# A change to a kernel

A Trainium2 kernel in Tile for eight cores. Each change is traced through the code before it is run; then its result is given, and at the end why.

## The inputs

From the reference program:

~~~python
D_MODEL = 2048
BATCH = 1
SEQ = 512
DEPTH = 2
GRID_W = 64
CTX_LEN = 256
HEAD_DIM = 128
Q_BLOCK = 128
ROPE_BASE = 10000.0
EPS = 1e-6
NEG_INF = -1e30
A_HEADS = 8
A_QK_DIM = 64
A_V_DIM = 128
B_HEADS = 8
B_KV_HEADS = 2
WINDOW = 128
NBAND = (WINDOW + Q_BLOCK - 1) // Q_BLOCK
PAD = NBAND * Q_BLOCK
BAND = (2 * NBAND + 1) * Q_BLOCK
C_HEADS = 8
C_KV_HEADS = 2
D_HEADS = 8
D_Q_RANK = 512
D_KV_RANK = 256
D_NOPE = 128
D_ROPE = 64
D_V = 128
A_Q = A_HEADS * 2 * A_QK_DIM
A_K = A_HEADS * 2 * A_QK_DIM
A_V = A_HEADS * A_V_DIM
A_IN = A_Q + A_K + A_V
B_Q = B_HEADS * HEAD_DIM
B_K = B_KV_HEADS * HEAD_DIM
B_V = B_KV_HEADS * HEAD_DIM
B_IN = B_Q + B_K + B_V
C_Q = C_HEADS * HEAD_DIM
C_K = C_KV_HEADS * HEAD_DIM
C_V = C_KV_HEADS * HEAD_DIM
C_IN = C_Q + C_K + C_V
D_IN = D_Q_RANK + D_KV_RANK + D_ROPE
MIX_WIDTH = A_HEADS * A_V_DIM + B_HEADS * HEAD_DIM
EVEN_IN = A_IN + B_IN + MIX_WIDTH
ODD_IN = C_IN + D_IN + MIX_WIDTH
N_EVEN = (DEPTH + 1) // 2
N_ODD = DEPTH // 2
def setup_float32(seed: int = 0) -> dict:
    key = jax.random.key(0)
    ks = jax.random.split(key, 23)
    n = lambda k, shape, s: jax.random.normal(k, shape, jnp.float32) * s
    gain = lambda k, shape: 1.0 + 0.02 * jax.random.normal(k, shape, jnp.float32)
    return {
        "x": n(ks[0], (BATCH, SEQ, D_MODEL), 1.0),
        "c": n(ks[1], (BATCH, D_MODEL), 1.0),
        "ctx": n(ks[2], (BATCH, CTX_LEN, D_MODEL), 1.0),
        "c_ctx": n(ks[3], (D_MODEL,), 1.0),
        "w_mod": n(ks[4], (DEPTH, D_MODEL, 3 * D_MODEL), 0.5 * D_MODEL ** -0.5),
        "b_mod": n(ks[5], (DEPTH, 3 * D_MODEL), 0.01),
        "norm_g": gain(ks[6], (DEPTH, D_MODEL)),
        "w_o": n(ks[7], (DEPTH, MIX_WIDTH, D_MODEL), MIX_WIDTH ** -0.5),
        "final_g": gain(ks[8], (D_MODEL,)),
        "e_w_in": n(ks[9], (N_EVEN, D_MODEL, EVEN_IN), D_MODEL ** -0.5),
        "a_lam_q1": n(ks[10], (N_EVEN, A_QK_DIM), 0.1),
        "a_lam_k1": n(ks[11], (N_EVEN, A_QK_DIM), 0.1),
        "a_lam_q2": n(ks[12], (N_EVEN, A_QK_DIM), 0.1),
        "a_lam_k2": n(ks[13], (N_EVEN, A_QK_DIM), 0.1),
        "a_sub_g": gain(ks[14], (N_EVEN, A_V_DIM)),
        "b_sink": n(ks[15], (N_EVEN, B_HEADS), 1.0),
        "o_w_in": n(ks[16], (N_ODD, D_MODEL, ODD_IN), D_MODEL ** -0.5),
        "c_q_g": gain(ks[17], (N_ODD, HEAD_DIM)),
        "c_k_g": gain(ks[18], (N_ODD, HEAD_DIM)),
        "d_q_a_g": gain(ks[19], (N_ODD, D_Q_RANK)),
        "d_kv_a_g": gain(ks[20], (N_ODD, D_KV_RANK)),
        "d_w_q_b": n(ks[21], (N_ODD, D_Q_RANK, D_HEADS * (D_NOPE + D_ROPE)), D_Q_RANK ** -0.5),
        "d_w_kv_b": n(ks[22], (N_ODD, D_KV_RANK, D_HEADS * (D_NOPE + D_V)), D_KV_RANK ** -0.5),
    }
def setup_float32(seed=0):
    import zlib
    import numpy as np
    out = dict(_drawn_inputs(seed))
    spreads = {}
    factors = {'b_mod': 8.0,
     'norm_g': 8.0,
     'final_g': 23.87,
     'a_lam_q1': 8.0,
     'a_lam_k1': 3.508,
     'a_lam_q2': 200.0,
     'a_lam_k2': 3.92,
     'a_sub_g': 8.0,
     'b_sink': 8.0,
     'c_q_g': 8.0,
     'c_k_g': 8.0,
     'd_q_a_g': 8.0,
     'd_kv_a_g': 8.0,
     'd_w_q_b': 5.155}
    for name, (base, spread) in spreads.items():
        noise = np.random.default_rng([zlib.crc32(name.encode()), seed]).standard_normal(out[name].shape)
        drawn = base * np.exp(spread * noise) if base else spread * noise
        out[name] = __import__('jax').numpy.asarray(drawn.astype(out[name].dtype))
    for name, factor in factors.items():
        out[name] = (out[name] * factor).astype(out[name].dtype)
    return out
def setup_inputs():
    return {k: jnp.asarray(v).astype(jnp.bfloat16) for k, v in setup_float32(0).items()}
~~~

## The kernel

This version passes the check below. Parts that the changes do not touch are left out, as marked.

~~~python
import math
import ml_dtypes
import numpy as np
import concourse.tile as tile
from concourse import bass, mybir
F32 = mybir.dt.float32
BF = mybir.dt.bfloat16
HF = mybir.dt.float16
ACT = mybir.ActivationFunctionType
ALU = mybir.AluOpType
AX = mybir.AxisListType
EPS = 1e-6
GROUPS = [list(range(8))]
MASKED = -1e30
def input_shard_spec():
    cores = ("core_a", "core_b", "hbm")
    return {
        "x": (None, None, cores),
        "ctx": (None, None, cores),
        "w_o": (None, None, cores),
        "norm_g": (None, cores),
        "final_g": (cores,),
    }
def _bc(a, d, n):
    shape = list(a.shape)
    shape[d] = n
    return a.broadcast_to(shape)
def _angles(dim):
    rows = 512 // 64
    row = np.repeat(np.arange(rows), 64).astype(np.float32)
    col = np.tile(np.arange(64), rows).astype(np.float32)
    n = dim // 4
    inv = (np.float32(10000.0) ** (-np.arange(n, dtype=np.float32) / np.float32(n))).astype(np.float32)
    ang = np.concatenate([row[:, None] * inv[None], col[:, None] * inv[None]], axis=-1)
    return np.cos(ang).astype(np.float32), np.sin(ang).astype(np.float32)
# ... lines 36 to 56 left out
def kernel(tc, ins, outs):
# ... lines 58 to 66 left out
    ident_d = nc.inline_tensor(np.eye(128, dtype=np.float32).astype(bf), "ident")
# ... lines 68 to 77 left out
    with ExitStack() as es:
# ... lines 79 to 90 left out
        def order(*engines):
            manual.clear()
            manual.update(engines)
            region[0].__exit__(None, None, None)
            region[0] = tc.manual_schedule(engines={getattr(mybir.EngineType, e) for e in engines})
            region[0].__enter__()
        def scores():
            return psc.tile([128, 1024], F32, name="sc")
        def pj():
            return ppj.tile([128, 1024], F32, name="pj")
        def tps(dt=HF):
            return ptp.tile([128, 1024], dt, name="tps")
        def ops():
            return po.tile([128, 512], F32, name="ops")
        loads = []
        wait_load = mybir.DependencyInfo(mybir.DependencyClass.Sync, mybir.DependencyReason.DATA)
        def kslices(dst, src):
            return nc.sync.dma_start(out=dst, in_=src.rearrange("(k p) n -> p k n", p=128))
        def load_after(i, prev):
            tc.add_manual_dep(i.ins, prev.ins.name, wait_load, reason="pace")
        def paced(dst, src):
            nk, n = dst.shape[1], dst.shape[2]
            step = nk if nk * n <= 1024 else max(2, 2048 // n)
            for k in range(0, nk, step):
                e = min(nk, k + step)
                i = kslices(dst[:, k:e, :], src[128 * k:128 * e, :])
                if len(loads) > 1:
                    tc.add_manual_dep(i.ins, loads[-2].ins.name, wait_load, reason="pace")
                loads.append(i)
        class Filler:
            def __init__(self):
                self.gens = []
                self.post = []
                self.clock = 0.0
                self.done = 0
            def add(self, *gens):
                self.gens.extend(gens)
            def later(self, us, fn):
                self.post.append([self.clock + us, fn])
            def spend(self, us):
                self.clock += us
                for p in list(self.post):
                    if p[0] <= self.clock:
                        self.post.remove(p)
                        p[1]()
            def step(self):
                try:
                    self.spend(next(self.gens[0]))
                except StopIteration:
                    self.gens.pop(0)
                    self.done += 1
            def run(self, us):
                end = self.clock + us
                while self.clock < end and self.gens:
                    self.step()
                self.spend(max(0.0, end - self.clock))
            def until(self, n):
                while self.done < n:
                    self.step()
            def drain(self):
                while self.gens:
                    self.step()
                while self.post:
                    self.spend(0.5)
        cvec = cp.tile([128, 2, 16], BF, name="cvec")
        nc.scalar.dma_start(out=cvec[:, 0, :], in_=ins["c"][0].rearrange("(p k) -> p k", k=16))
        nc.scalar.dma_start(out=cvec[:, 1, :], in_=ins["c_ctx"][:].rearrange("(p k) -> p k", k=16))
        identb = cp.tile([128, 128], BF, name="identb")
        nc.scalar.dma_start(out=identb[:], in_=ident_d[:])
        vrow = ap.tile([106, 128], BF, name="kvs")
# ... lines 161 to 164 left out
        def load_wm(name, parts):
            t = wp.tile([128, 16, len(parts), 256], BF, name=name)
            for i, (l, sec) in enumerate(parts):
                nc.sync.dma_start(
                    out=t[:, :, i, :],
                    in_=ins["w_mod"][l][:, bass.ds(psp * 256 + 2048 * sec, 256)].rearrange("(p k) n -> p k n", k=16))
            return t
        xnat = ap.tile([128, 6, 256], BF, name="xnat")
# ... lines 173 to 176 left out
        W0a = wp.tile([128, 16, 4, 128], BF, name="t4")
        def load_a(s):
            return kslices(W0a[:, :, s, :], w0[:, bass.ds(psp * 128 + 1024 * s, 128)])
        load_a(2)
        ident = cp.tile([128, 128], HF, name="ident")
        nc.vector.tensor_copy(ident[:], identb[:])
        identf = cp.tile([128, 128], F32, name="identf")
        nc.vector.tensor_copy(identf[:], identb[:])
        onesb = cp.tile([128, 1], HF, name="onesb")
        nc.vector.memset(onesb[:], 1.0)
        onesf = cp.tile([128, 128], F32, name="onesf")
        nc.vector.memset(onesf[:], 1.0)
        mhalf = cp.tile([128, 8], F32, name="mhalf")
        nc.vector.memset(mhalf[:], -0.5)
        def rsqrt(dst, src):
            n = src.shape[1]
            nc.gpsimd.tensor_tensor(out=dst, in0=src, in1=mhalf[0:src.shape[0], 0:n], op=ALU.pow)
        def block(outs_, n, stream=None):
            return tc.collective(replica_groups=GROUPS, shared_outs=outs_, sems=n, stream=stream)
        def bcast(cc, i, dst, src, pat="R p f -> S p R f"):
            inc = cc.remote_dma_broadcast_einops(dst, src, remote_sem=cc.sems[i], repeat=pat)
            cc.wait_inc(cc.sems[i], inc, acquire=[dst])
        def allgather(dst, src, stream=None):
            with block([dst], 1, stream) as cc:
                bcast(cc, 0, dst, src)
        cth = cp.tile([128, 2, 16], F32, name="cth")
# ... lines 203 to 205 left out
        cs = cp.tile([128, 16, 2, 2], HF, name="cs")
# ... lines 207 to 209 left out
        vT = cp.tile([128, 106], F32, name="vT")
        bm = cp.tile([128, 6, 2], F32, name="bm")
        def load_vT():
            t_ = tps(BF)
            nc.tensor.transpose(t_[:, 0:106], vrow[:], identb[0:106, 0:106])
            nc.vector.tensor_copy(vT[:], t_[:, 0:106])
            nc.vector.tensor_copy(bm[:], vT[:, 0:96].rearrange("p (a j) -> p a j", j=16)[:, :, bass.ds(pdve * 2, 2)])
        modT = cp.tile([128, 12, 2], F32, name="modT")
        def mod_mm(ps, c0, wm, i, t):
            for k in range(16):
                nc.tensor.matmul(ps[:, c0:c0 + 4], lhsT=wm[:, k, i, 128 * t:128 * t + 128],
                                 rhs=cs[:, k].rearrange("p h v -> p (h v)"), start=(k == 0), stop=(k == 15))
        def mod_fin(ps, c0, j):
            m = sp.tile([128, 4], F32, name="mod_s")
            nc.vector.tensor_copy(m[:], ps[:, c0:c0 + 4])
            nc.vector.scalar_tensor_tensor(out=modT[:, j, :], in0=m[:, 0:2], scalar=bm[:, (j // 6) * 3 + j % 3, (j // 3) % 2:(j // 3) % 2 + 1], in1=m[:, 2:4],
                                           op0=ALU.add, op1=ALU.add)
        acol = cp.tile([128, 2, 2, 2], F32, name="acol")
        def mod_cols(l, t):
            nc.vector.tensor_scalar(acol[:, l, t, :], modT[:, l * 6 + t * 3 + 1, :], 1.0,
                                    vT[:, 96 + 2 * l + t:97 + 2 * l + t], op0=ALU.add, op1=ALU.mult)
        xT = ap.tile([128, 2, 768], F32, name="xT")
        sq = ap.tile([128, 2, 768], HF, name="sq")
# ... lines 233 to 238 left out
        def stats_send(cc, i, got, n, first=0):
            ps = scores()
            for d0 in range(0, n, 512):
                d1 = min(n, d0 + 512)
                for t in range(2):
                    nc.tensor.matmul(ps[0:1, d0:d1], lhsT=onesb[:], rhs=sq[:, t, first + d0:first + d1], start=(t == 0),
                                     stop=(t == 1))
            row = tp.tile([1, 768], F32, name="gth", bufs=1)
            nc.scalar.copy(row[:, 0:n], ps[0:1, 0:n])
            bcast(cc, i, got[:, 0:n], row[:, 0:n], "R v f -> S (R v) f")
        def stats_got():
            return tp.tile([8, 768], F32, name="rowg", bufs=1)
        def stats_rstd(got, n):
            ps = ops()
            for j in range(n // 128):
                nc.tensor.matmul(ps[:, j:j + 1], lhsT=got[:, 128 * j:128 * j + 128], rhs=onesf[0:8, 0:1],
                                 start=True, stop=True)
            m = sp.tile([128, 8], F32, name="rs_m")
            nc.vector.tensor_scalar(m[:, 0:n // 128], ps[:, 0:n // 128], 256.0 / 2048, EPS, op0=ALU.mult, op1=ALU.add)
            r = sp.tile([128, 8], F32, name="rs_r")
            rsqrt(r[:, 0:n // 128], m[:, 0:n // 128])
            return r
        rb = ap.tile([128, 768], F32, name="rb")
        oc = cp.tile([98, 96], F32, name="oc")
        lh2 = cp.tile([98, 96], F32, name="lh2")
        def rstd_diag(got, n):
            r = stats_rstd(got, n)
            dg = tp.tile([128, 6, 128], F32, name="u")
            nb = n // 128
            nc.vector.tensor_tensor(out=dg[:, 0:nb], in0=_bc(identf[:].unsqueeze(1), 1, nb),
                                    in1=_bc(r[:, 0:nb].unsqueeze(2), 2, 128), op=ALU.mult)
            return dg
        def rstd_bcast(dg, n):
            ps = pj()
            for j in range(n // 128):
                nc.tensor.matmul(ps[:, 128 * j:128 * j + 128], lhsT=onesf[:], rhs=dg[:, j, :], start=True, stop=True)
            nc.scalar.copy(rb[:, 0:n], ps[:, 0:n])
        def own_lh2(dst, got):
            gown = tp.tile([8, 96], F32, name="gown", bufs=1)
            nc.vector.tensor_copy(gown[:, 0:64], got[:, bass.ds(pdve * 64, 64)])
            nc.vector.tensor_copy(gown[:, 64:96], got[:, bass.ds(pdve * 32 + 512, 32)])
            ps = ops()
            nc.tensor.matmul(ps[0:96, 0:1], lhsT=gown[:], rhs=onesf[0:8, 0:1], start=True, stop=True)
            m = sp.tile([98, 1], F32, name="own_m")
            nc.vector.tensor_scalar(m[0:96, :], ps[0:96, 0:1], 256.0 / 2048, EPS, op0=ALU.mult, op1=ALU.add)
            ro = sp.tile([98, 1], F32, name="own_r")
            nc.gpsimd.memset(ro[96:98, :], 1.0)
            rsqrt(ro[0:96, :], m[0:96, :])
            return nc.vector.tensor_scalar(dst, oc[:], ro[:], None, op0=ALU.mult)
        def new_hs(name):
            return ap.tile([128, 2, 770], HF, name=name)
        def put_h(hs, l, t, shift):
            h_last[0] = nc.vector.tensor_scalar(hs[:, t, 0:512], xT[:, t, 0:512], acol[:, l, t, 0:1], None, op0=ALU.mult)
            nc.scalar.activation(hs[:, t, 512:768], xT[:, t, 512:768], ACT.Copy, scale=acol[:, l, t, 1:2])
            shift()
            nc.gpsimd.tensor_copy(hs[:, t, 768:770], modT[:, l * 6 + t * 3, :])
        h_last = [None]
        def put_lo(lo, hs, l, t):
            for v, (a, b) in enumerate([(0, 512), (512, 768)]):
                nc.vector.scalar_tensor_tensor(out=lo[:, t, a:b], in0=xT[:, t, a:b], scalar=acol[:, l, t, v:v + 1],
                                               in1=hs[:, t, a:b], op0=ALU.mult, op1=ALU.subtract)
            nc.gpsimd.tensor_tensor(out=lo[:, t, 768:770], in0=modT[:, l * 6 + t * 3, :], in1=hs[:, t, 768:770],
                                    op=ALU.subtract)
# ... lines 302 to 305 left out
        hgs = [ap.tile([128, 8, 770], HF, name="big%d" % t) for t in range(2)]
        hlo = wp.tile([128, 2, 8, 770], HF, name="lo")
# ... lines 308 to 323 left out
        HI = [hgs[0][:], hgs[1][:]]
        LO = [hlo[:, 0], hlo[:, 1]]
        perm = cp.tile([128, 2, 128], F32, name="perm")
        nc.sync.dma_start(out=perm[:], in_=perm_d[:].rearrange("p (t n) -> p t n", t=2))
        townt = cp.tile([96, 192], F32, name="townt")
        nc.sync.dma_start(out=townt[:], in_=own_d[bass.ds(psp * 96, 96), :])
        nc.sync.dma_start(out=oc[:], in_=oc_d[:])
        lamv = cp.tile([128, 4, 64], BF, name="lamv")
        for i, nm in enumerate(["a_lam_q1", "a_lam_k1", "a_lam_q2", "a_lam_k2"]):
            nc.sync.dma_start(out=lamv[:, i, :], in_=_bc(ins[nm][0:1, :], 0, 128))
        sinkb = cp.tile([128, 1], BF, name="sinkb")
        nc.sync.dma_start(out=sinkb[:], in_=_bc(ins["b_sink"][0:1, bass.ds(psp, 1)], 0, 128))
        subg = cp.tile([128, 1], BF, name="subg")
        nc.sync.dma_start(out=subg[:], in_=ins["a_sub_g"][0].rearrange("(p o) -> p o", o=1))
        mask = cp.tile([128, 256], BF, name="mask")
        nc.sync.dma_start(out=mask[:], in_=mask_d[:])
        gqb = cp.tile([128, 1], BF, name="gqb")
        nc.sync.dma_start(out=gqb[:], in_=ins["c_q_g"][0].rearrange("(p o) -> p o", o=1))
        gk = cp.tile([96, 128], BF, name="gk")
        nc.sync.dma_start(out=gk[:], in_=_bc(ins["c_k_g"][0:1, :], 0, 96))
        fg = cp.tile([128, 256], BF, name="fg")
        nc.sync.dma_start(out=fg[:], in_=_bc(ins["final_g"][:].rearrange("(o n) -> o n", o=1), 0, 128))
        load_after(load_a(0), h_last[0])
        tabT = cp.tile([128, 4, 512], F32, name="tabT")
# ... lines 348 to 350 left out
        later = [(0, 2), (1, 2), (1, 0), (1, 1)]
        wml = [load_wm("t1", [later[0]])]
        W0g = wp.tile([128, 16, 2, 128], BF, name="t6")
# ... lines 354 to 357 left out
        W0v = wp.tile([128, 16, 256], BF, name="wo0")
        kslices(W0v[:], w0[:, 4352:4608])
        W0k = wp.tile([128, 16, 256], BF, name="t1")
# ... lines 361 to 363 left out
        def rope(dst, src, cos, sin, g, h):
            p = src.shape[0]
            ta = tp.tile([128, 256], F32, name="ropea", bufs=1)
            tb = tp.tile([128, 256], F32, name="ropeb", bufs=1)
            va = ta[0:p, 0:g * 2 * h].rearrange("p (g t f) -> p g t f", g=g, t=2)
            vb = tb[0:p, 0:g * 2 * h].rearrange("p (g t f) -> p g t f", g=g, t=2)
            nc.vector.tensor_tensor(out=va, in0=src,
                                    in1=_bc(_bc(cos.unsqueeze(1).unsqueeze(1), 1, g), 2, 2), op=ALU.mult)
            sb = _bc(sin.unsqueeze(1), 1, g)
            nc.vector.scalar_tensor_tensor(out=vb[:, :, 0, :], in0=src[:, :, 1, :], scalar=-1.0, in1=sb,
                                           op0=ALU.mult, op1=ALU.mult)
            nc.vector.tensor_tensor(out=vb[:, :, 1, :], in0=src[:, :, 0, :], in1=sb, op=ALU.mult)
            nc.gpsimd.tensor_tensor(out=dst, in0=va, in1=vb, op=ALU.add)
        def rope_mm(src, kind, p=128, ps=None, lhsT=None):
            ps = ops() if ps is None else ps
            nc.tensor.matmul(ps[0:p, :], lhsT=perm[0:p, kind, 0:p] if lhsT is None else lhsT, rhs=src, start=True, stop=True)
            return ps
        def ropeT(dst, src, ps, kind, p=128, scale=1.0, gain=None):
            qc = tp.tile([128, 512], F32, name="rqc", bufs=1)
            qs = tp.tile([128, 512], F32, name="rqs", bufs=1)
            nc.vector.scalar_tensor_tensor(out=qc[0:p, :], in0=src, scalar=scale if gain is None else gain,
                                           in1=tabT[0:p, 2 * kind, :],
                                           op0=ALU.mult, op1=ALU.mult)
            nc.vector.scalar_tensor_tensor(out=qs[0:p, :], in0=ps[0:p, :], scalar=scale, in1=tabT[0:p, 2 * kind + 1, :],
                                           op0=ALU.mult, op1=ALU.mult)
            nc.gpsimd.tensor_tensor(out=dst, in0=qc[0:p, :], in1=qs[0:p, :], op=ALU.add)
        def project(s, parts, W, n):
            last = len(parts) - 1
            for i, h in enumerate(parts):
                for R in range(8):
                    a, z, k = (i == 0 and R == 0), (i == last and R == 7), 2 * R + i % 2
                    nc.tensor.matmul(s[:, 0:512], lhsT=W(k), rhs=h[:, R, 0:512], start=a, stop=z)
                    if n > 512:
                        nc.tensor.matmul(s[:, 512:n + 2], lhsT=W(k), rhs=h[:, R, 512:n + 2], start=a, stop=z)
                    else:
                        nc.tensor.matmul(s[:, 512:514], lhsT=W(k), rhs=h[:, R, 512:514], start=a, stop=z)
                    yield 0.4 if n > 512 else 0.28
        def denorm(s, n):
            bcols = sp.tile([128, 2], F32, name="bc")
            nc.vector.tensor_copy(bcols[:], s[:, n:n + 2])
            u = tp.tile([128, 768], F32, name="u")
            nc.vector.tensor_tensor(out=u[:, 0:n], in0=s[:, 0:n], in1=rb[:, 0:n], op=ALU.mult)
            nc.scalar.activation(u[:, 0:512], u[:, 0:512], ACT.Identity, bias=bcols[:, 0:1])
            if n > 512:
                nc.vector.tensor_scalar(u[:, 512:n], u[:, 512:n], bcols[:, 1:2], None, op0=ALU.add)
            return u
        fill = Filler()
        qkT = ap.tile([128, 3, 2, 768], HF, name="qkT")
        vA = ap.tile([128, 6, 128], HF, name="vA")
        gT = ap.tile([128, 2, 768], HF, name="gT")
        SB = 128 ** -0.5
        def gen_v():
            s = scores()
            yield from project(s, HI, lambda k: W0a[:, k, 2, :], 768)
            u = denorm(s, 768)
            raw = tp.tile([128, 768], HF, name="raw", bufs=1)
            nc.scalar.copy(raw[:], u[:])
            def post():
                t_ = tps()
                for j in range(6):
                    nc.tensor.transpose(t_[:, 128 * j:128 * j + 128], raw[:, 128 * j:128 * j + 128], ident[:])
                nc.scalar.copy(vA[:], t_[:, 0:768].rearrange("p (j n) -> p j n", n=128))
            fill.later(3.2, post)
        def gen_qk(pool, w, slot, kind, scale):
            s = pool()
            yield from project(s, HI + LO, lambda k: W0a[:, k, w, :], 768)
            u = denorm(s, 768)
            def post():
                ropeT(u[:, 0:512], u[:, 0:512], rope_mm(u[:, 0:512], kind), kind, scale=scale)
                nc.gpsimd.tensor_scalar(u[:, 512:768], u[:, 512:768], scale, None, op0=ALU.mult)
                nc.scalar.copy(qkT[:, slot, 0, :], u[:])
                nc.vector.tensor_tensor(out=qkT[:, slot, 1, :], in0=u[:], in1=qkT[:, slot, 0, :], op=ALU.subtract)
            fill.later(2.6, post)
        def gen_gate(W, h, hg, n, pool=pj):
            s = pool()
            yield from project(s, hg, lambda k: W[:, k, h, :], n)
            u = denorm(s, n)
            th = tp.tile([128, 768], HF, name="gth", bufs=1)
            nc.scalar.activation(th[:, 0:n], u[:, 0:n], ACT.Tanh, scale=0.5)
            nc.vector.scalar_tensor_tensor(out=gT[:, h, 0:n], in0=th[:, 0:n], scalar=1.0, in1=u[:, 0:n],
                                           op0=ALU.add, op1=ALU.mult)
        after = mybir.DependencyInfo(mybir.DependencyClass.NoSync, mybir.DependencyReason.DATA)
        def hold(i, prev, engine):
            if prev is not None and engine not in manual:
                tc.add_manual_dep(i.ins, prev.ins.name, after, reason="order")
        def own_slices(parts, name, prev=None):
            o = ap.tile([128, 2, 8, 98], HF, name=name)
            for t in range(2):
                for d, w, src in ((0, 64, bass.ds(pdve * 64, 64)), (64, 32, bass.ds(pdve * 32 + 512, 32)),
                                  (96, 2, slice(768, 770))):
                    i = nc.vector.tensor_copy(o[:, t, :, d:d + w], parts[t][:, :, src])
                    hold(i, prev, "DVE")
            return o
        kvg_t = []
        def gen_mod(i):
            l, sec = later[i]
            ps = ops()
            for t in range(2):
                mod_mm(ps, 4 * t, wml[i], 0, t)
            for t in range(2):
                mod_fin(ps, 4 * t, l * 6 + t * 3 + sec)
            if i == 3:
                for t in range(2):
                    mod_cols(1, t)
            yield 1.2
        def gen_own0():
# ... lines 470 to 485 left out
            ssb = tp.tile([128, 512], F32, name="rqc", bufs=1)
            nc.scalar.copy(ssb[0:98, :], s[0:98, 0:512])
            def post():
                ps = ops()
                nc.tensor.matmul(ps[0:96, :], lhsT=lh2[:], rhs=ssb[0:98, :], start=True, stop=True)
                kf = tp.tile([96, 256], F32, name="ckn", bufs=1)
                rope(kf[:].rearrange("p (g t f) -> p g t f", g=2, t=2),
                     ps[0:96, 0:256].rearrange("p (g t f) -> p g t f", g=2, t=2),
                     townt[:, 64:128], townt[:, 128:192], 2, 64)
                kvn = tp.tile([96, 768], HF, name="nat", bufs=1)
                nc.scalar.copy(kvn[:, 512:768], ps[0:96, 256:512])
                nc.scalar.copy(kvn[:, 0:256], kf[:])
                nc.vector.tensor_tensor(out=kvn[:, 256:512], in0=kf[:], in1=kvn[:, 0:256], op=ALU.subtract)
                def post2():
                    t_ = tps()
                    for j in range(6):
                        nc.tensor.transpose(t_[:, 96 * j:96 * j + 96], kvn[:, 128 * j:128 * j + 128], ident[0:96, 0:96])
                    kvs = ap.tile([128, 576], HF, name="kvs")
                    nc.scalar.copy(kvs[:], t_[:, 0:576])
                    kvg = ap.tile([128, 8, 576], HF, name="kvg")
                    kvg_t.append(kvg)
                    allgather(kvg[:], kvs[:], "kv")
                fill.later(5.5, post2)
            fill.later(1.0, post)
        ysrc = ap.tile([128, 2, 768], HF, name="hs")
        def softmax(s_view, n, sinkcol=None, scale=1.0):
            nm = sp.tile([128, 1], F32, name="nm")
# ... lines 513 to 518 left out
            P = tp.tile([128, 768], HF, name="P", bufs=3)
            sm = sp.tile([128, 1], F32, name="sm")
# ... lines 521 to 524 left out
            if sinkcol is not None:
                es_ = sp.tile([128, 1], F32, name="es_")
# ... lines 527 to 529 left out
        flip = [0]
        def evac(dst, src):
            flip[0] ^= 1
            if flip[0]:
                nc.vector.tensor_copy(dst, src)
            else:
                nc.scalar.copy(dst, src)
        def put_y(ti, h, src, scal):
            return nc.vector.scalar_tensor_tensor(out=ysrc[:, h, 128 * ti:128 * ti + 128], in0=src, scalar=scal,
                                           in1=gT[:, h, 128 * ti:128 * ti + 128], op0=ALU.mult, op1=ALU.mult)
        def A_scores(ti):
# ... lines 541 to 551 left out
            def finish():
                (P1, s1), (P2, s2) = Ps
                r1 = sp.tile([128, 1], F32, name="r1")
                nc.vector.reciprocal(r1[:], s1[:])
                nc.vector.tensor_scalar(P1[:, 0:n], P1[:, 0:n], r1[:], kap[:, 1:2], op0=ALU.mult, op1=ALU.mult)
                r2 = sp.tile([128, 1], F32, name="r2")
                nc.vector.reciprocal(r2[:], s2[:])
                nc.vector.tensor_scalar(r2[:], r2[:], kap[:, 2:3], None, op0=ALU.mult)
                nc.vector.scalar_tensor_tensor(out=P1[:, 0:n], in0=P2[:, 0:n], scalar=r2[:], in1=P1[:, 0:n],
                                               op0=ALU.mult, op1=ALU.add)
                return P1, n
            return finish
        def p_transposes(P, n, kp, t_=None):
            nk = n // kp
            t_ = t_ or tps()
            PT = tp.tile([128, 1024], HF, name="PT")
            for j0, j1 in ((0, min(4, nk)), (4, nk)):
                if j0 < j1:
                    for j in range(j0, j1):
                        nc.tensor.transpose(t_[0:kp, 128 * j:128 * j + 128], P[:, kp * j:kp * j + kp], ident[:])
                    evac(PT[0:kp, 128 * j0:128 * j1], t_[0:kp, 128 * j0:128 * j1])
            return PT, nk
        def A_values(ti, PT, nk):
            kt0 = 0 if ti < 4 else 4
            o = ops()
            for j in range(nk):
                nc.tensor.matmul(o[:, 0:128], lhsT=PT[:, 128 * j:128 * j + 128], rhs=vA[:, kt0 + j, :],
                                 start=(j == 0), stop=(j == nk - 1))
            junk = tp.tile([128, 128], HF, name="junk")
            ss = sp.tile([128, 1], F32, name="ss")
            nc.scalar.activation(junk[:], o[:, 0:128], ACT.Square, scale=0.0625, accum_out=ss[:])
            e = sp.tile([128, 1], F32, name="e")
            nc.vector.tensor_scalar(e[:], ss[:], 256.0 / 128, kap[:, 3:4], op0=ALU.mult, op1=ALU.add)
            rs = sp.tile([128, 1], F32, name="rs")
            rsqrt(rs[:], e[:])
            y = tp.tile([128, 128], HF, name="y")
            nc.vector.tensor_scalar(y[:], o[:, 0:128], rs[:], None, op0=ALU.mult)
            return y
        def A_out(ti, y):
            t2 = tps()
            nc.tensor.transpose(t2[:, 0:128], y[:], ident[:])
            return put_y(ti, 0, t2[:, 0:128], sg[:])
        v_last = [None]
        def v_out(o, PT, nk, kp, vparts):
            for j in range(nk):
                v_last[0] = nc.tensor.matmul(o, lhsT=vparts[j], rhs=PT[0:kp, 128 * j:128 * j + 128],
                                             start=(j == 0), stop=(j == nk - 1))
            return o
        head = pdve // 4
        kTB = ap.tile([128, 768], HF, name="kTB")
        kTBl = ap.tile([128, 768], HF, name="kTBl")
        vB = ap.tile([128, 6, 128], HF, name="vB")
        def B_keys():
            kvg0 = kvg_t[0][:]
            vTB = ap.tile([128, 768], HF, name="vTB")
            for dst, j0 in ((kTB, 0), (kTBl, 2), (vTB, 4)):
                for a, b, n, d in ((0, 512, 64, 0), (512, 768, 32, 64)):
                    nc.vector.tensor_copy(dst[:, a:b].rearrange("p (r n) -> p r n", n=n),
                                          kvg0[:, :, bass.ds(head * 96 + 96 * j0 + d, n)])
            t_ = tps()
            for j in range(6):
                nc.tensor.transpose(t_[:, 128 * j:128 * j + 128], vTB[:, 128 * j:128 * j + 128], ident[:])
            nc.scalar.copy(vB[:], t_[:, 0:768].rearrange("p (j n) -> p j n", n=128))
# ... lines 615 to 622 left out
        lamp = cp.tile([128, 2, 64], F32, name="lamp")
        lams = cp.tile([128, 2], F32, name="lams")
# ... lines 625 to 628 left out
        lame = cp.tile([128, 2], F32, name="lame")
        nc.scalar.activation(lame[:], lams[:], ACT.Exp)
        nlam = cp.tile([128, 1], F32, name="nlam")
        nc.vector.tensor_tensor(out=nlam[:], in0=lame[:, 1:2], in1=lame[:, 0:1], op=ALU.subtract)
        nc.vector.tensor_scalar(nlam[:], nlam[:], -0.2, None, op0=ALU.add)
        sink = cp.tile([128, 2], F32, name="sink")
        hold(nc.vector.tensor_copy(sink[:, 0:1], sinkb[:]), lh2_0, "DVE")
        hold(nc.vector.tensor_scalar(sink[:, 1:2], sinkb[:], -1.0, None, op0=ALU.mult), lh2_0, "DVE")
        kap = cp.tile([128, 4], F32, name="kap")
# ... lines 638 to 642 left out
        gqc = cp.tile([128, 1], F32, name="gqc")
        hold(nc.vector.tensor_copy(gqc[:], gqb[:]), lh2_0, "DVE")
        permg = cp.tile([128, 128], F32, name="permg")
        nc.gpsimd.tensor_scalar(permg[:], perm[:, 1, :], gqc[:], None, op0=ALU.mult)
        sg = cp.tile([128, 1], F32, name="sg")
# ... lines 648 to 653 left out
        for i, ti in enumerate(seq):
# ... lines 655 to 668 left out
        ygs = [ap.tile([128, 8, 768], HF, name="big%d" % h) for h in range(2)]
        yb = ygs[1][:].rearrange("p r n -> p (r n)").rearrange("p (c r n) -> p c r n", c=2, r=8)
        yblock = block([ygs[0][:], ygs[1][:]], 3)
        cc = yblock.__enter__()
        bcast(cc, 0, ygs[0][:], ysrc[:, 0, :])
        w1 = ins["o_w_in"][0]
        W1b = wp.tile([128, 16, 384], BF, name="t4")
        W1x = wp.tile([128, 16, 832], BF, name="lo")
# ... lines 677 to 680 left out
        wo0 = wp.tile([128, 16, 256], BF, name="wo0")
        paced(wo0[:], ins["w_o"][0])
        W1ck = wp.tile([128, 16, 256], BF, name="t1")
        paced(W1ck[:], w1[:, 1024:1280])
        def normalise(P, sm, n):
            def finish():
                r = sp.tile([128, 1], F32, name="rB")
                nc.vector.reciprocal(r[:], sm[:])
                nc.vector.tensor_scalar(P[:, 0:n], P[:, 0:n], r[:], None, op0=ALU.mult)
                return P, n
            return finish
# ... lines 692 to 714 left out
        def gen_half0(t, pool):
            so.append(pool())
            for R in range(8):
                for c in range(2):
                    hold(nc.tensor.matmul(so[t][:, 512 * c:512 * c + 384], lhsT=wo0[:, R, 128 * t:128 * t + 128],
                                          rhs=ygs[0][:, R, 384 * c:384 * c + 384], start=(R == 0), stop=False),
                         v_last[0], "PE")
                yield 0.4
        P = {0: B_scores(0), 1: B_scores(1)}
# ... lines 724 to 726 left out
        for ti in range(6):
# ... lines 728 to 743 left out
        W1g = wp.tile([128, 16, 2, 128], BF, name="t6")
        for s in range(2):
            paced(W1g[:, :, s, :], w1[:, bass.ds(psp * 128 + 2368 + 1024 * s, 128)])
        wqb = wp.tile([128, 4, 192], BF, name="wqb")
        paced(wqb[:], ins["d_w_q_b"][0][:, bass.ds(psp * 192, 192)])
        wkvb = wp.tile([128, 2, 256], BF, name="wkvb")
# ... lines 750 to 756 left out
        def half1(c):
            for t in range(2):
                for R in range(8):
                    nc.tensor.matmul(so[t][:, 512 * c:512 * c + 384], lhsT=wo0[:, 8 + R, 128 * t:128 * t + 128],
                                     rhs=yb[:, c, R, :], start=False, stop=(R == 7))
        hs = ap.tile([128, 2, 514], HF, name="kvgc")
        oslot = ap.tile([128, 8, 2, 98], HF, name="hown")
        hown = ap.tile([128, 8, 2, 98], HF, name="hown2")
        got1 = stats_got()
        HI = [ap.tile([128, 8, 514], HF, name="big%d" % t) for t in range(2)]
        with block([hown[:], got1[:], HI[0][:], HI[1][:]], 4, "h") as cc:
# ... lines 768 to 786 left out
            inc = cc.remote_dma_broadcast_einops(hown[:].rearrange("p r t n -> p r (t n)"),
                                                 oslot[:].rearrange("p s t n -> p s (t n)"),
                                                 remote_sem=cc.sems[0], rearrange="R p s f -> s p R f")
            cc.wait_inc(cc.sems[0], inc, acquire=[hown[:]])
            for t in range(2):
                nc.scalar.activation(sq[:, t, :], xT[:, t, :], ACT.Square, scale=0.0625)
# ... lines 793 to 797 left out
        HI = [h[:] for h in HI]
# ... lines 799 to 801 left out
        def own_mm(part, ts):
            ps, a, b, W = own_parts[part]
            for t in ts:
                for R in range(8):
                    nc.tensor.matmul(ps[0:98, a:b], lhsT=hown[:, R, t, :], rhs=W(2 * R + t),
                                     start=(t == R == 0), stop=(t == 1 and R == 7))
        lh2h = cp.tile([98, 96], HF, name="lh2h")
        ssb = tp.tile([98, 1344], HF, name="u")
# ... lines 810 to 816 left out
        nat = tp.tile([96, 1344], HF, name="nat", bufs=1)
        jk = tp.tile([96, 512], HF, name="gth", bufs=1)
        ckn = tp.tile([96, 256], F32, name="ckn", bufs=1)
        kvs1 = ap.tile([128, 384], HF, name="kvs")
        kvg1 = ap.tile([128, 8, 384], HF, name="kvgc")
        kvg = ap.tile([128, 8, 544], HF, name="kvg")
        nc.tensor.matmul(sB[0:96, 0:512], lhsT=lh2h[:], rhs=ssb[:, 0:512], start=True, stop=True)
        st = sp.tile([96, 2], F32, name="stk")
# ... lines 825 to 828 left out
        rst = sp.tile([96, 2], F32, name="rstk")
# ... lines 830 to 841 left out
        st = sp.tile([96, 2], F32, name="stk")
# ... lines 843 to 845 left out
        rst = sp.tile([96, 2], F32, name="rstk")
        rsqrt(rst[:], st[:])
        rope(nat[:, 1280:1344].rearrange("p (g t f) -> p g t f", g=1, t=2),
             pk[0:96, 256:320].rearrange("p (g t f) -> p g t f", g=1, t=2), townt[:, 0:32], townt[:, 32:64], 1, 32)
        nc.scalar.activation(nat[:, 0:512], pq[0:96, :], ACT.Copy, scale=rst[:, 0:1])
        nc.vector.tensor_scalar(nat[:, 512:768], pk[0:96, 0:256], rst[:, 1:2], None, op0=ALU.mult)
        def gen_cq():
            s = pj()
            yield from project(s, HI, lambda k: W1b[:, k, 0:128], 512)
            bcols = sp.tile([128, 2], F32, name="bc")
            nc.vector.tensor_copy(bcols[:], s[:, 512:514])
            u = tp.tile([128, 768], F32, name="u")
            nc.vector.tensor_tensor(out=u[:, 0:512], in0=s[:, 0:512], in1=rb[:, 0:512], op=ALU.mult)
            nc.vector.tensor_scalar(u[:, 0:512], u[:, 0:512], bcols[:, 0:1], None, op0=ALU.add)
            qsq = tp.tile([128, 512], HF, name="gth", bufs=1)
            nc.scalar.activation(qsq[:], u[:, 0:512], ACT.Square, scale=0.0625)
            def post():
                pst = ops()
                for ti in range(4):
                    nc.tensor.matmul(pst[:, ti:ti + 1], lhsT=qsq[:, 128 * ti:128 * ti + 128], rhs=onesb[:],
                                     start=True, stop=True)
                stq = sp.tile([128, 4], F32, name="stq")
                nc.vector.tensor_scalar(stq[:], pst[:, 0:4], 256.0, 128 * EPS, op0=ALU.mult, op1=ALU.add)
                ropeT(qTC, u[:, 0:512], rope_mm(u[:, 0:512], 1, lhsT=permg[:]), 1, gain=gqc[:])
                rsqrt(rq[:], stq[:])
            fill.later(2.6, post)
        rq = cp.tile([128, 4], F32, name="rq")
        q1T = ap.tile([128, 3, 768], HF, name="qkT")
        qTC, qTD, qpT = q1T[:, 0, 0:512], q1T[:, 1, 0:512], q1T[0:64, 2, 0:512]
        gT = ap.tile([128, 2, 768], HF, name="gT")
        first_gen = fill.done
        fill.add(gen_cq(), gen_gate(W1g, 0, HI, 512), gen_gate(W1g, 1, HI, 512))
        fill.run(1.1)
        t_ = tps()
        for j in range(4):
            nc.tensor.transpose(t_[:, 96 * j:96 * j + 96], nat[:, 768 + 128 * j:896 + 128 * j], ident[0:96, 0:96])
        nc.scalar.copy(kvs1[:], t_[:, 0:384])
        lat = block([kvg1[:], kvg[:]], 2, "kv")
        cc = lat.__enter__()
        bcast(cc, 0, kvg1[:], kvs1[:])
        fill.until(first_gen + 1)
        t_ = tps()
        for j in range(4):
            nc.tensor.transpose(t_[:, 64 * j:64 * j + 64], nat[0:64, 128 * j:128 * j + 128], ident[0:64, 0:64])
        for j in range(2):
            nc.tensor.transpose(t_[:, 256 + 96 * j:352 + 96 * j], nat[:, 512 + 128 * j:640 + 128 * j],
                                ident[0:96, 0:96])
        nc.tensor.transpose(t_[0:64, 448:544], nat[:, 1280:1344], ident[0:96, 0:96])
        kvs2 = ap.tile([128, 544], HF, name="kvs2")
        nc.gpsimd.memset(kvs2[64:128, 448:544], 0.0)
# ... lines 896 to 899 left out
        ysrc1 = ap.tile([128, 2, 512], HF, name="hs")
        def put_y1(ti, h, src):
            nc.vector.scalar_tensor_tensor(
                out=ysrc1[:, h, 128 * ti:128 * ti + 128], in0=src, scalar=0.5,
                in1=gT[:, h, 128 * ti:128 * ti + 128], op0=ALU.mult, op1=ALU.mult)
        def C_scores(ti):
            s = scores()
            for d0, w in ((0, 512), (512, 256)):
                nc.tensor.matmul(s[:, d0:d0 + w], lhsT=qTC[:, 128 * ti:128 * ti + 128], rhs=kTC[:, d0:d0 + w],
                                 start=True, stop=True)
            return normalise(*softmax(s[:, 0:768], 768, scale=rq[:, ti:ti + 1]), 768)
        kTC = ap.tile([128, 768], HF, name="kTB")
        vTC = ap.tile([128, 768], HF, name="vTB")
        for dst, c0 in ((kTC, 0), (vTC, 192)):
            nc.vector.tensor_copy(dst[:].rearrange("p (r n) -> p r n", n=96), kvg1[:, :, bass.ds(head * 96 + c0, 96)])
        fill.run(2.8)
        vC = ap.tile([96, 8, 128], HF, name="vA")
        t_ = tps()
        for R in range(8):
            nc.tensor.transpose(t_[0:96, 128 * R:128 * R + 128], vTC[:, 96 * R:96 * R + 96], ident[:])
        nc.scalar.copy(vC[:], t_[0:96, :].rearrange("p (j n) -> p j n", n=128))
        fill.until(first_gen + 2)
        P = {0: C_scores(0)}
        SD = 192 ** -0.5
        kTD = ap.tile([128, 8, 96], HF, name="kTD")
        vD = ap.tile([96, 8, 128], HF, name="vB")
        def gen_D():
            s = sq_ = pj()
            for j in range(4):
                hold(nc.tensor.matmul(s[:, 0:512], lhsT=wqb[:, j, 0:128], rhs=kvg[:, :, 64 * j:64 * j + 64],
                                      start=(j == 0), stop=(j == 3)), v_last[0], "PE")
            nc.vector.tensor_copy(qTD, s[:, 0:512])
            yield 1.05
            for j in range(4):
                nc.tensor.matmul(s[0:64, 512:1024], lhsT=wqb[:, j, 128:192], rhs=kvg[:, :, 64 * j:64 * j + 64],
                                 start=(j == 0), stop=(j == 3))
            praw = tp.tile([128, 768], F32, name="u")
            nc.scalar.copy(praw[0:64, 0:512], s[0:64, 512:1024])
            yield 1.05
            ropeT(qpT, praw[0:64, 0:512], rope_mm(praw[0:64, 0:512], 0, 64, sq_[:, 0:512]), 0, 64)
            yield 0.55
            s = pj()
            for hh in range(2):
                for j in range(2):
                    nc.tensor.matmul(s[:, 512 * hh:512 * hh + 384], lhsT=wkvb[:, j, 0:128],
                                     rhs=kvg[:, 4 * hh:4 * hh + 4, 256 + 96 * j:352 + 96 * j],
                                     start=(j == 0), stop=(j == 1))
            for hh in range(2):
                evac(kTD[:, 4 * hh:4 * hh + 4, :], s[:, 512 * hh:512 * hh + 384].rearrange("p (r n) -> p r n", n=96))
            yield 0.8
            s = pj()
            for R in range(8):
                for j in range(2):
                    nc.tensor.matmul(s[0:96, 128 * R:128 * R + 128], lhsT=kvg[:, R, 256 + 96 * j:352 + 96 * j],
                                     rhs=wkvb[:, j, 128:256], start=(j == 0), stop=(j == 1))
            for hh in range(2):
                evac(vD[:, 4 * hh:4 * hh + 4, :], s[0:96, 512 * hh:512 * hh + 512].rearrange("p (r n) -> p r n", n=128))
            yield 1.1
        def D_scores(ti):
            qc = slice(128 * ti, 128 * ti + 128)
            s = scores()
            for hh in range(2):
                sl = s[:, 512 * hh:512 * hh + 384]
                nc.tensor.matmul(sl, lhsT=qTD[:, qc], rhs=kTD[:, 4 * hh:4 * hh + 4, :], start=True, stop=False)
                nc.tensor.matmul(sl, lhsT=qpT[:, qc], rhs=kvg[0:64, 4 * hh:4 * hh + 4, 448:544], start=False, stop=True)
            sv = s[:].rearrange("p (a b) -> p a b", a=2)[:, :, 0:384]
            nm = sp.tile([128, 1], F32, name="nm")
            nc.vector.tensor_reduce(out=nm[:], in_=sv, axis=AX.XY, op=ALU.max, negate=True)
            nc.vector.tensor_scalar(nm[:], nm[:], SD, None, op0=ALU.mult)
            P = tp.tile([128, 768], HF, name="P", bufs=3)
            sm = sp.tile([128, 1], F32, name="sm")
            nc.scalar.activation(P[:].rearrange("p (a b) -> p a b", a=2), sv, ACT.Exp, bias=nm[:], scale=SD,
                                 accum_out=sm[:])
            return normalise(P, sm, 768)
        wo1 = wp.tile([128, 16, 256], BF, name="wo0")
        wo1_load = kslices(wo1[:], ins["w_o"][1])
        tc.add_manual_dep(wo1_load.ins, lh2_1.ins.name, wait_load, reason="pace")
        yg1 = [ap.tile([128, 8, 512], HF, name="big%d" % h) for h in range(2)]
        yb1 = yg1[1][:].rearrange("p r n -> p (r n)").rearrange("p (c r n) -> p c r n", c=2, r=8)
        got2 = stats_got()
        gotc = tp.tile([8, 256], F32, name="gown", bufs=1)
        got2 = [got2[:, 0:256], gotc[:]]
        fin = wp.tile([128, 4, 8, 256], BF, name="lo")
        last = block([yg1[0][:], yg1[1][:], got2[0], got2[1], fin[:]], 9)
        cc = last.__enter__()
        fill.add(gen_D())
        def so1(t, c):
            return so_[:, 512 * c + 256 * t:512 * c + 256 * t + 256]
        def gen_half0_1():
            for t in range(2):
                for R in range(8):
                    for c in range(2):
                        hold(nc.tensor.matmul(so1(t, c), lhsT=wo1[:, R, 128 * t:128 * t + 128],
                                              rhs=yg1[0][:, R, 256 * c:256 * c + 256], start=(t == R == 0), stop=False),
                             v_last[0], "PE")
                    yield 0.28
        steps = [(C_scores, vC, 0, t) for t in range(4)] + [(D_scores, vD, 1, t) for t in range(4)]
        P[1] = C_scores(1)
        p = P.pop(0)()
        tC = tps()
        for i, (f, v, h, ti) in enumerate(steps):
            if i == 2:
                fill.drain()
                so_ = pj()
            PT, nk = p_transposes(*p, 96, tC)
            if i < 7:
                p = P.pop(i + 1)()
            if i < 6:
                P[i + 2] = steps[i + 2][0](steps[i + 2][3])
            fill.run(2.0 if i < 4 else 1.0)
            if ti == 0:
                oC = ops()
            o = v_out(oC[:, 128 * ti:128 * ti + 128], PT, nk, 96, [v[:, R, :] for R in range(8)])
            put_y1(ti, h, o)
            if i == 3:
                bcast(cc, 0, yg1[0][:], ysrc1[:, 0, :])
            if i == 5:
                bcast(cc, 1, yb1[:, 0], ysrc1[:, 1, 0:256])
                fill.add(gen_half0_1())
        bcast(cc, 2, yb1[:, 1], ysrc1[:, 1, 256:512])
        fill.drain()
        order("SP", "Pool")
        x2 = ap.tile([128, 2, 512], F32, name="kvg")
        ob = ap.tile([128, 4, 256], BF, name="xnat")
# ... lines 1024 to 1053 left out
~~~

## The check

Each version is built for the chip and then run in the instruction-level simulator with its race detector on. The run must end, and the outputs must be finite and agree with the reference within bounds. A version can fail by a data race, a semaphore race, a deadlock, NaN or inf, wrong values, a read of memory that it has not written, or a refusal by the build. The simulator fills memory that was never written with NaN and refuses most reads of bytes that still belong to an earlier tile. Tile gives a tile its slot at its first write; tiles of one tag take their slots in the order in which the code first writes them, while other ready work may be reordered; a deadlock over slots is found when the kernel is built.

## Change 1, to the kernel above

~~~diff
--- before.py
+++ after.py
@@ -378,7 +378,7 @@
             ps = ops() if ps is None else ps
             nc.tensor.matmul(ps[0:p, :], lhsT=perm[0:p, kind, 0:p] if lhsT is None else lhsT, rhs=src, start=True, stop=True)
             return ps
-        def ropeT(dst, src, ps, kind, p=128, scale=1.0, gain=None):
+        def ropeT(dst, src, ps, kind, p=128, scale=1.0, gain=None, add=None):
             qc = tp.tile([128, 512], F32, name="rqc", bufs=1)
             qs = tp.tile([128, 512], F32, name="rqs", bufs=1)
             nc.vector.scalar_tensor_tensor(out=qc[0:p, :], in0=src, scalar=scale if gain is None else gain,
@@ -386,7 +386,7 @@
                                            op0=ALU.mult, op1=ALU.mult)
             nc.vector.scalar_tensor_tensor(out=qs[0:p, :], in0=ps[0:p, :], scalar=scale, in1=tabT[0:p, 2 * kind + 1, :],
                                            op0=ALU.mult, op1=ALU.mult)
-            nc.gpsimd.tensor_tensor(out=dst, in0=qc[0:p, :], in1=qs[0:p, :], op=ALU.add)
+            (add or nc.gpsimd).tensor_tensor(out=dst, in0=qc[0:p, :], in1=qs[0:p, :], op=ALU.add)
         def project(s, parts, W, n):
             last = len(parts) - 1
             for i, h in enumerate(parts):
@@ -565,10 +565,10 @@
             nk = n // kp
             t_ = t_ or tps()
             PT = tp.tile([128, 1024], HF, name="PT")
+            for j in range(nk):
+                nc.tensor.transpose(t_[0:kp, 128 * j:128 * j + 128], P[:, kp * j:kp * j + kp], ident[:])
             for j0, j1 in ((0, min(4, nk)), (4, nk)):
                 if j0 < j1:
-                    for j in range(j0, j1):
-                        nc.tensor.transpose(t_[0:kp, 128 * j:128 * j + 128], P[:, kp * j:kp * j + kp], ident[:])
                     evac(PT[0:kp, 128 * j0:128 * j1], t_[0:kp, 128 * j0:128 * j1])
             return PT, nk
         def A_values(ti, PT, nk):
@@ -859,22 +859,25 @@
             nc.vector.tensor_scalar(u[:, 0:512], u[:, 0:512], bcols[:, 0:1], None, op0=ALU.add)
             qsq = tp.tile([128, 512], HF, name="gth", bufs=1)
             nc.scalar.activation(qsq[:], u[:, 0:512], ACT.Square, scale=0.0625)
+            sc_ = scores()
+            def rope_():
+                ropeT(qTC, u[:, 0:512], rope_mm(u[:, 0:512], 1, ps=sc_[:, 0:512], lhsT=permg[:]), 1, gain=gqc[:],
+                      add=nc.vector)
             def post():
-                pst = ops()
                 for ti in range(4):
-                    nc.tensor.matmul(pst[:, ti:ti + 1], lhsT=qsq[:, 128 * ti:128 * ti + 128], rhs=onesb[:],
+                    nc.tensor.matmul(sc_[:, 512 + ti:513 + ti], lhsT=qsq[:, 128 * ti:128 * ti + 128], rhs=onesb[:],
                                      start=True, stop=True)
                 stq = sp.tile([128, 4], F32, name="stq")
-                nc.vector.tensor_scalar(stq[:], pst[:, 0:4], 256.0, 128 * EPS, op0=ALU.mult, op1=ALU.add)
-                ropeT(qTC, u[:, 0:512], rope_mm(u[:, 0:512], 1, lhsT=permg[:]), 1, gain=gqc[:])
+                nc.vector.tensor_scalar(stq[:], sc_[:, 512:516], 256.0, 128 * EPS, op0=ALU.mult, op1=ALU.add)
                 rsqrt(rq[:], stq[:])
-            fill.later(2.6, post)
+            fill.later(1.4, rope_)
+            fill.later(1.41, post)
         rq = cp.tile([128, 4], F32, name="rq")
         q1T = ap.tile([128, 3, 768], HF, name="qkT")
         qTC, qTD, qpT = q1T[:, 0, 0:512], q1T[:, 1, 0:512], q1T[0:64, 2, 0:512]
         gT = ap.tile([128, 2, 768], HF, name="gT")
         first_gen = fill.done
-        fill.add(gen_cq(), gen_gate(W1g, 0, HI, 512), gen_gate(W1g, 1, HI, 512))
+        fill.add(gen_cq(), gen_gate(W1g, 0, HI, 512))
         fill.run(1.1)
         t_ = tps()
         for j in range(4):
@@ -912,13 +915,13 @@
         vTC = ap.tile([128, 768], HF, name="vTB")
         for dst, c0 in ((kTC, 0), (vTC, 192)):
             nc.vector.tensor_copy(dst[:].rearrange("p (r n) -> p r n", n=96), kvg1[:, :, bass.ds(head * 96 + c0, 96)])
-        fill.run(2.8)
+        fill.run(1.0)
         vC = ap.tile([96, 8, 128], HF, name="vA")
         t_ = tps()
         for R in range(8):
             nc.tensor.transpose(t_[0:96, 128 * R:128 * R + 128], vTC[:, 96 * R:96 * R + 96], ident[:])
         nc.scalar.copy(vC[:], t_[0:96, :].rearrange("p (j n) -> p j n", n=128))
-        fill.until(first_gen + 2)
+        fill.run(0.6)
         P = {0: C_scores(0)}
         SD = 192 ** -0.5
         kTD = ap.tile([128, 8, 96], HF, name="kTD")
@@ -982,7 +985,7 @@
         fin = wp.tile([128, 4, 8, 256], BF, name="lo")
         last = block([yg1[0][:], yg1[1][:], got2[0], got2[1], fin[:]], 9)
         cc = last.__enter__()
-        fill.add(gen_D())
+        fill.add(gen_D(), gen_gate(W1g, 1, HI, 512))
         def so1(t, c):
             return so_[:, 512 * c + 256 * t:512 * c + 256 * t + 256]
         def gen_half0_1():
@@ -995,10 +998,11 @@
                     yield 0.28
         steps = [(C_scores, vC, 0, t) for t in range(4)] + [(D_scores, vD, 1, t) for t in range(4)]
         P[1] = C_scores(1)
+        fill.until(first_gen + 2)
         p = P.pop(0)()
         tC = tps()
         for i, (f, v, h, ti) in enumerate(steps):
-            if i == 2:
+            if i == 4:
                 fill.drain()
                 so_ = pj()
             PT, nk = p_transposes(*p, 96, tC)
@@ -1006,7 +1010,7 @@
                 p = P.pop(i + 1)()
             if i < 6:
                 P[i + 2] = steps[i + 2][0](steps[i + 2][3])
-            fill.run(2.0 if i < 4 else 1.0)
+            fill.run((2.1, 2.2, 2.3, 2.0)[i] if i < 4 else 1.0)
             if ti == 0:
                 oC = ops()
             o = v_out(oC[:, 128 * ti:128 * ti + 128], PT, nk, 96, [v[:, R, :] for R in range(8)])
~~~

### Trace

1. The diff, in order.
 - `ropeT`: a new `add=None` picks the engine of the last add.
 - `p_transposes`: all `nk` transposes into `t_` now come before the evacuations.
 - `gen_cq`: `pst = ops()` and the default `ops()` of `rope_mm` become one `sc_ = scores()`, with columns 0:512 for the rotation and 512:516 for the sums. The callback splits into `rope_` at 1.4 and `post` at 1.41.
 - `fill.add`: gate 1 leaves the first list.
 - `fill.run(2.8)` becomes 1.0, and `fill.until(first_gen + 2)` becomes `fill.run(0.6)`.
 - Gate 1 is queued after `gen_D()`.
 - `fill.until(first_gen + 2)` moves to after `C_scores(1)`.
 - The drain and `so_ = pj()` move from i=2 to i=4, and the run times become 2.1, 2.2, 2.3, 2.0.

2. `add=nc.vector` reads `qc` and `qs`, F32 in SBUF from partition 0, and writes `qTC`, fp16 in SBUF from partition 0. The quadrants agree, so the Trainium skill's page on VectorE gives no hang for two SBUF inputs that start in one quadrant. `qc` and `qs` are written by the two preceding VectorE instructions, and Tile supplies the wait. Other callers pass no `add` and keep `nc.gpsimd`. Legal.

3. `p_transposes` for C and D: n=768, kp=96, nk=8. Transposes j=0, 3 and 7 write columns 0:128, 384:512 and 896:1024 of `t_[0:96]`. Eight times 128 fp16 is 2048 bytes, one bank. The evacuations then take 0:512 and 512:1024, all written. For nk=2 the ranges are (0,2) and an empty one; for nk=6 they are (0,4) and (4,6), with `range(nk)` covering both. Two evacuations may fall on VectorE and ScalarE in the same bank, but Tile serializes two engines on one bank of a tensor. The next call into `tC` waits for these reads. The values are unchanged.

4. `sc_` is [128,1024] F32, two banks. `rope_mm(..., ps=sc_[:, 0:512], lhsT=permg[:])` writes bank 0 completely, and `ropeT` reads `ps[0:128, :]`, 512 columns. The four sums, each `start=True, stop=True`, write columns 512 to 515 of bank 1. As the Trainium skill's PSUM page has it, `first_mm` clears bits and not data, so column 512 survives the start of column 513, and no column accumulates later. `stq` reads exactly 512:516. Each VectorE instruction has at most one PSUM input.

5. Is the score slot free for `sc_`? Its first write is in `rope_`. The visible earlier score tiles, such as `sB`, have their readers before `gen_cq`. C_scores(0) and C_scores(1) write their tiles later, and the last readers of `sc_`, `qs` and `stq`, depend on neither of them. The pool depth is left out, but even a single slot leaves an ordered chain here.

6. Are `qTC` and `rq` written before `C_scores(0)`? Let T be the clock when `gen_cq` ends inside `fill.until(first_gen + 1)`. Gate 0 yields 0.28 per trip, 16 trips. `fill.run(1.0)` makes four trips, to T+1.12. `fill.run(0.6)` ends at T+1.72 and makes trips at 1.40, 1.68 and 1.96. `rope_` fires at 1.40 or, with rounding, at 1.68; `post` fires at 1.68. Both are traced before `P = {0: C_scores(0)}`. Any run inside lines 896 to 899 could only advance the clock. Closed by `fill.run(0.6)`.

7. Do `u` and `qsq` live long enough? Gate 0 asks for the next `u` and for `gth` only after its sixteenth yield, at T+4.48. The reads in `rope_` and `post` are traced at T+1.68 at the latest. No single-slot cycle.

8. Gate 0 feeds `gT[:, 0]`, read by `put_y1` at i=0. The list is gate 0, gen_D, gate 1. The moved `fill.until(first_gen + 2)` ends gate 0 before the loop, so the read has its writer.

9. D_scores(0) is traced at i=2 as `P[4]`, and the drain now comes later. Is gen_D fully traced by then? Clock from the loop's start: i=0 runs 2.1, so D1 (1.05) and D2 (2.10). i=1 runs 2.2, so D3 (0.55), D4 (1.35) and D5 (2.45). D5's code, through both `vD` evacuations, runs before its yield. So `qTD`, `qpT`, `kTD` and `vD` are all traced at the end of i=1. If rounding leaves 2.10 just under its end, D3 falls in i=0 and i=1 goes further. D_scores(0) has its data on either path.

10. HI and `yg1` share tags `big0` and `big1`. Does gate 1 still read HI after the broadcast writes `yg1[0]` at i=3? After D5, i=2 runs 2.3: the end of gen_D costs nothing, eight trips make 2.24, and a ninth makes 2.52. At i=3, seven trips make 1.96, below 2.0, so one more step ends the generator and traces `denorm`, `th` and `gT[:, 1]`. That run precedes `bcast(cc, 0, yg1[0][:], ...)`. The margin is 0.04, well above float error, and the rounded path of step 9 finishes earlier. All HI readers come first in the code.

11. The block was entered earlier, and its ready signals depend on HI being free. Could they block the Pool add of `qpT`? On PE, D_scores(0), which needs that add, now precedes gate 1's matmuls. A cycle would need the ready signal to sit in Pool order ahead of that add. No printed line places it there: the slot comes at the first write, which is the broadcast at i=3, after the add of D3. What remains is the builder's placement, which the printed lines do not settle.

12. The `pj` tiles: D1, D4, D5 and gate 1 are written in turn. Each predecessor's reads are traced before the next write, and D3's rotation stays in the first. At i=4 the drain finds nothing left and `so_ = pj()` follows. `gen_half0_1`, added at i=5, writes it only afterwards, so `so_` exists. `oC` holds an `ops` slot over i=0 to 3; gen_D passes `sq_[:, 0:512]` and gate 1 uses no `ops`, so nothing waits inside that span.

13. `put_y1` with h=1 starts at i=4, after gate 1's write of `gT[:, 1]`. `W1g` (tag `t6`) and `rb` have no printed writer between their old and new use. `x2` takes `kvg` after the loop.

14. Weighing: no step found a missing writer, an illegal operand or a changed value. The riskiest new access is gate 1's late read of HI beside the reuse of `big0`, closed by the 2.0 run at i=3, which traces its last matmul before the broadcast. The remaining doubt is a slot deadlock through unseen ready signals. The forecast is that the version passes.

Verdict before the run: it passes the check (chance of passing: 74 in 100).

### Result

The version deadlocked.

~~~text
concourse.bass_interp.DeadlockException: Deadlock detected!
Tile big0_2018 (needed by I-2023, InstRemoteDMABroadcastHostgenTriggerAnt from kernel.py::987) is waiting for a slot of tag 'big0' (without tag= or offset=, a tile's tag is its name) of pool 'act' (bufs=1); all of that tag's slots are held by big0_1683.
Tile big1_2019 (needed by I-2023, InstRemoteDMABroadcastHostgenTriggerAnt from kernel.py::987) is waiting for a slot of tag 'big1' (without tag= or offset=, a tile's tag is its name) of pool 'act' (bufs=1); all of that tag's slots are held by big1_1684.
If the tiles on a line above must be live at the same time, raise bufs= for their tag or give some of them another tag.
Core 0, ins I-2024, InstRegisterAlu from kernel.py::987 deadlocked waiting for instruction I-2023, InstRemoteDMABroadcastHostgenTriggerAnt from kernel.py::987 to start in instruction I-2024
Core 0, ins I-2137, InstTensorTensor from kernel.py::389 deadlocked waiting for instruction I-2024, InstRegisterAlu from kernel.py::987 to start in instruction I-2137
Core 0, ins I-2189, InstMatmult from kernel.py::967 deadlocked waiting for instruction I-2137, InstTensorTensor from kernel.py::389 to complete in instruction I-2189
Core 0, ins I-2190, InstMatmult from kernel.py::966 deadlocked waiting for instruction I-2189, InstMatmult from kernel.py::967 to start in instruction I-2190
Core 0, ins I-2191, InstMatmult from kernel.py::967 deadlocked waiting for instruction I-2137, InstTensorTensor from kernel.py::389 to complete in instruction I-2191
Core 0, ins I-2191, InstMatmult from kernel.py::967 deadlocked waiting for instruction I-2189, InstMatmult from kernel.py::967 to start in instruction I-2191
Core 0, ins I-2191, InstMatmult from kernel.py::967 deadlocked waiting for instruction I-2190, InstMatmult from kernel.py::966 to start in instruction I-2191
[cut]
~~~

## Why change 1 failed

Another version passed the same check. Against the failing version:

~~~diff
--- before.py
+++ after.py
@@ -977,14 +977,10 @@
         wo1 = wp.tile([128, 16, 256], BF, name="wo0")
         wo1_load = kslices(wo1[:], ins["w_o"][1])
         tc.add_manual_dep(wo1_load.ins, lh2_1.ins.name, wait_load, reason="pace")
-        yg1 = [ap.tile([128, 8, 512], HF, name="big%d" % h) for h in range(2)]
-        yb1 = yg1[1][:].rearrange("p r n -> p (r n)").rearrange("p (c r n) -> p c r n", c=2, r=8)
         got2 = stats_got()
         gotc = tp.tile([8, 256], F32, name="gown", bufs=1)
         got2 = [got2[:, 0:256], gotc[:]]
         fin = wp.tile([128, 4, 8, 256], BF, name="lo")
-        last = block([yg1[0][:], yg1[1][:], got2[0], got2[1], fin[:]], 9)
-        cc = last.__enter__()
         fill.add(gen_D(), gen_gate(W1g, 1, HI, 512))
         def so1(t, c):
             return so_[:, 512 * c + 256 * t:512 * c + 256 * t + 256]
@@ -1003,14 +999,19 @@
         tC = tps()
         for i, (f, v, h, ti) in enumerate(steps):
             if i == 4:
-                fill.drain()
                 so_ = pj()
             PT, nk = p_transposes(*p, 96, tC)
             if i < 7:
                 p = P.pop(i + 1)()
             if i < 6:
                 P[i + 2] = steps[i + 2][0](steps[i + 2][3])
-            fill.run((2.1, 2.2, 2.3, 2.0)[i] if i < 4 else 1.0)
+            if i == 3:
+                fill.drain()
+                yg1 = [ap.tile([128, 8, 512], HF, name="big%d" % h) for h in range(2)]
+                yb1 = yg1[1][:].rearrange("p r n -> p (r n)").rearrange("p (c r n) -> p c r n", c=2, r=8)
+                last = block([yg1[0][:], yg1[1][:], got2[0], got2[1], fin[:]], 9)
+                cc = last.__enter__()
+            fill.run((2.1, 2.5, 2.8, 0.0)[i] if i < 4 else 1.0)
             if ti == 0:
                 oC = ops()
             o = v_out(oC[:, 128 * ti:128 * ti + 128], PT, nk, 96, [v[:, R, :] for R in range(8)])
~~~

Entering the last collective emits a Pool trigger, I-2023, at `cc = last.__enter__()`. The message says this trigger needs `big0_2018` and `big1_2019`, whose only slots (bufs=1) are held by `big0_1683` and `big1_1684`, the old `HI` tiles. They are released only after every reader, gate 1 among them.

The change put gate 1 behind gen_D: `fill.add(gen_D(), gen_gate(W1g, 1, HI, 512))`. The wait then closes on itself:
- On Pool, the add of `ropeT` (I-2137, which writes `qpT`) waits for I-2024, and that waits for I-2023.
- On PE, the `D_scores` matmul I-2189, with `lhsT=qpT[:, qc]`, waits for I-2137.
- Gate 1's matmuls are coded after `D_scores(0)` at i=2, so they queue behind I-2189. The list is cut before it shows this link, but gate 1 makes the only reads of `HI` coded after the add of D3, and the printed lines show PE matmuls waiting for earlier ones to start.
- Without them the `HI` slots stay held, so I-2023 never starts.

The passing kernel listed gate 1 before gen_D, so no reader of `HI` stood behind `qpT`.

Hunk 1 removes the early tiles and block. Hunk 2 enters the block at i=3 after `fill.drain()`, behind the add and all of gate 1. That cures the cycle. The run times change too, but all of gate 1 except its first trip still follows `D_scores(0)`, so the place of the entry is what matters. The deciding rule, that entry claims the shared outputs on Pool, comes from the message.

On a chip. The build stops while the instructions are being ordered, so no program exists and nothing reaches a chip.

The trace in hindsight. Step 11 went wrong. It named the exact cycle, then argued it away with "the slot comes at the first write, which is the broadcast at i=3", leaving only the builder's placement open. It assumed that nothing which needs the slots stands in Pool order at the entry of the block.

The printed order was enough to suspect otherwise. `last = block([yg1[0][:], yg1[1][:], ...], 9)` hands the new tiles over as `shared_outs`, and `__enter__()` stands before `fill.add(gen_D(), ...)`, whose D3 adds on `nc.gpsimd`. Peers may push into these buffers only once they are free, so the announcement at entry has to wait for the `HI` readers.

Step 10 shares the error: it compared gate 1 with the broadcast at i=3 instead of with the entry. Its clock counts hold on recount: 2.24 and 2.52 at i=2, 1.96 below 2.0 at i=3. Step 14 therefore named the right access but closed it with the wrong line.

To carry over. When readers of a buffer are coded after the entry of a collective whose shared outputs reuse its slots, check that none of them depends, through another engine's queue, on a Pool instruction issued after that entry.
